# Zero-filling the y_scr tiles beyond the guaranteed minimum before the expert loop, from an SBUF block of zeros reused from the scan scratch

A Trainium2 kernel in raw Bass, reviewed for correctness before it was run.

## The reference

~~~python
import math
import jax, jax.numpy as jnp
from jax import lax
import numpy as np
D_MODEL = 1024
BATCH = 1
SEQ = 128
DEPTH = 1
DEC_BATCH = 1
DEC_SEQ = 512
PAST_LEN = 128
GRID_W = 64
D_MIX = D_MODEL
N_HEADS_A = 8
HEAD_DIM_A = 64
D_ATT = N_HEADS_A * HEAD_DIM_A
WIN_R = 8
WIN_C = 16
Q_BLOCK = 128
D_RNN = D_MODEL // 4
RG_BLOCKS = 4
RG_BLK = D_RNN // RG_BLOCKS
RG_CONV = 4
RG_C = 8.0
D_HY = D_MODEL // 4
HY_ORDER = 2
HY_CONV = 3
POS_EMB_DIM = 33
FILTER_HIDDEN = 64
N_GROUPS = 4
EXPERTS_PER_GROUP = 4
N_EXPERTS = N_GROUPS * EXPERTS_PER_GROUP
D_EXPERT = 256
TOP_K = 2
D_IN = 3 * D_ATT + 2 * D_RNN + 3 * D_HY
ALPHA = (2.0 * DEPTH) ** 0.25
OUT_SCALE = (8.0 * DEPTH) ** -0.25
LN_EPS = 1e-5
F32 = jnp.float32
kernel_name = 'hybrid_natten_rglru_hyena_hmoe_step'
def layer_norm(x, g=None, b=None):
    xf = x.astype(F32)
    mu = jnp.mean(xf, axis=-1, keepdims=True)
    var = jnp.mean(jnp.square(xf - mu), axis=-1, keepdims=True)
    y = (xf - mu) * lax.rsqrt(var + LN_EPS)
    if g is not None:
        y = y * g.astype(F32) + b.astype(F32)
    return y.astype(x.dtype)
def modulation(cond, w_mod, b_mod):
    m = jnp.einsum('...d,de->...e', jax.nn.silu(cond), w_mod) + b_mod
    return jnp.split(m, 6, axis=-1)
def depthwise_conv(x, w, b, pad_left):
    width = w.shape[0]
    L = x.shape[1]
    xp = jnp.pad(x, ((0, 0), (pad_left, width - 1 - pad_left), (0, 0)))
    y = b
    for k in range(width):
        y = y + xp[:, k:k + L] * w[k]
    return y
def split_projection(u, w_in):
    Bn, L, _ = u.shape
    z = jnp.einsum('bld,de->ble', u, w_in)
    q, k, v, xr, gate, hy = jnp.split(
        z, [D_ATT, 2 * D_ATT, 3 * D_ATT, 3 * D_ATT + D_RNN, 3 * D_ATT + 2 * D_RNN], axis=-1)
    heads = lambda t: t.reshape(Bn, L, N_HEADS_A, HEAD_DIM_A)
    return heads(q), heads(k), heads(v), xr, gate, hy
def context_attention(q, k, v):
    Bn, Lc, H, d = q.shape
    scale = d ** -0.5
    qb = q.reshape(Bn, Lc // Q_BLOCK, Q_BLOCK, H, d).transpose(1, 0, 2, 3, 4)
    def block(qi):
        s = jnp.einsum('bqhd,bkhd->bhqk', qi, k).astype(F32) * scale
        p = jax.nn.softmax(s, axis=-1).astype(v.dtype)
        return jnp.einsum('bhqk,bkhd->bqhd', p, v)
    o = lax.map(block, qb)
    return o.transpose(1, 0, 2, 3, 4).reshape(Bn, Lc, H * d)
def neighbourhood_attention(q, k, v, k_ctx, v_ctx, rpb):
    Bn, L, H, d = q.shape
    rows = L // GRID_W
    wr = min(WIN_R, rows)
    scale = d ** -0.5
    qg = q.reshape(Bn, rows, GRID_W, H, d).transpose(1, 0, 2, 3, 4)
    kg = k.reshape(Bn, rows, GRID_W, H, d)
    vg = v.reshape(Bn, rows, GRID_W, H, d)
    cols = jnp.arange(GRID_W)
    c_start = jnp.clip(cols - WIN_C // 2, 0, GRID_W - WIN_C)
    col_mask = (cols[None, :] >= c_start[:, None]) & (cols[None, :] < c_start[:, None] + WIN_C)
    dc_idx = jnp.clip(cols[None, :] - cols[:, None], -(WIN_C - 1), WIN_C - 1) + (WIN_C - 1)
    rpb_c = rpb[:, :, dc_idx]
    def row(args):
        r, qr = args
        start = jnp.clip(r - wr // 2, 0, rows - wr)
        kb = lax.dynamic_slice_in_dim(kg, start, wr, axis=1)
        vb = lax.dynamic_slice_in_dim(vg, start, wr, axis=1)
        dr_idx = start + jnp.arange(wr) - r + (WIN_R - 1)
        bias = jnp.take(rpb_c, dr_idx, axis=1).transpose(0, 2, 1, 3)
        s_lat = jnp.einsum('bqhd,bikhd->bhqik', qr, kb).astype(F32) * scale + bias.astype(F32)
        s_lat = jnp.where(col_mask[None, None, :, None, :], s_lat, -jnp.inf)
        s_ctx = jnp.einsum('bqhd,bchd->bhqc', qr, k_ctx).astype(F32) * scale
        s = jnp.concatenate([s_lat.reshape(Bn, H, GRID_W, wr * GRID_W), s_ctx], axis=-1)
        p = jax.nn.softmax(s, axis=-1).astype(v.dtype)
        p_lat = p[..., :wr * GRID_W].reshape(Bn, H, GRID_W, wr, GRID_W)
        p_ctx = p[..., wr * GRID_W:]
        return (jnp.einsum('bhqik,bikhd->bqhd', p_lat, vb)
                + jnp.einsum('bhqc,bchd->bqhd', p_ctx, v_ctx))
    o = lax.map(row, (jnp.arange(rows), qg))
    return o.transpose(1, 0, 2, 3, 4).reshape(Bn, L, H * d)
def linear_scan(a, b, h0):
    if h0 is not None:
        b = b.at[:, 0].add(a[:, 0] * h0)
    def combine(e1, e2):
        a1, b1 = e1
        a2, b2 = e2
        return a1 * a2, a2 * b1 + b2
    _, h = lax.associative_scan(combine, (a, b), axis=1)
    return h
def rglru(xr, gate, conv_w, conv_b, wa, ba, wx, bx, lam, h0):
    Bn, L, _ = xr.shape
    xc = depthwise_conv(xr, conv_w, conv_b, RG_CONV // 2)
    xb = xc.reshape(Bn, L, RG_BLOCKS, RG_BLK)
    r = jax.nn.sigmoid(jnp.einsum('blnk,enkj->eblnj', xb, wa).reshape(2, Bn, L, D_RNN)
                       + ba[:, None, None, :])
    i = jax.nn.sigmoid(jnp.einsum('blnk,enkj->eblnj', xb, wx).reshape(2, Bn, L, D_RNN)
                       + bx[:, None, None, :])
    log_a = -RG_C * r.astype(F32) * jax.nn.softplus(-lam.astype(F32))[:, None, None, :]
    a = jnp.exp(log_a)
    b = jnp.sqrt(-jnp.expm1(2.0 * log_a)) * i.astype(F32) * xc.astype(F32)[None]
    h0f = None if h0 is None else h0[:, 0].astype(F32)
    h0b = None if h0 is None else h0[:, 1].astype(F32)
    h_f = linear_scan(a[0], b[0], h0f)
    h_b = jnp.flip(linear_scan(jnp.flip(a[1], axis=1), jnp.flip(b[1], axis=1), h0b), axis=1)
    y = (h_f + h_b).astype(xr.dtype) * jax.nn.gelu(gate)
    return y, h_f, h_b
def hyena_filters(L, w1, b1, w2, b2, w3, freq, decay):
    pos = jnp.arange(L, dtype=F32)
    t = jnp.linspace(0.0, 1.0, L, dtype=F32)
    bands = (POS_EMB_DIM - 1) // 2
    f = jnp.linspace(1e-4, bands - 1, bands, dtype=F32)
    ang = (2.0 * math.pi / L) * pos[:, None] * f[None, :]
    feats = jnp.concatenate([t[:, None], jnp.cos(ang), -jnp.sin(ang)], axis=-1)
    freq = freq.astype(F32)
    h = jnp.sin(freq[0] * (feats @ w1.astype(F32) + b1.astype(F32)))
    h = jnp.sin(freq[1] * (h @ w2.astype(F32) + b2.astype(F32)))
    h = (h @ w3.astype(F32)).reshape(L, 2 * HY_ORDER, D_HY).transpose(1, 0, 2)
    window = jnp.exp(-t[None, :, None] * jnp.abs(decay.astype(F32))[:, None, :])
    return h * window
def hyena(hy, conv_w, conv_b, w1, b1, w2, b2, w3, freq, decay, skip):
    Bn, L, _ = hy.shape
    hc = depthwise_conv(hy, conv_w, conv_b, HY_CONV // 2)
    v, x1, x2 = jnp.split(hc, 3, axis=-1)
    filt = hyena_filters(L, w1, b1, w2, b2, w3, freq, decay)
    f_fwd, f_bwd = filt[:HY_ORDER], filt[HY_ORDER:]
    circ_filter = jnp.concatenate(
        [f_fwd, jnp.zeros((HY_ORDER, 1, D_HY), F32), jnp.flip(f_bwd[:, 1:], axis=1)], axis=1)
    filt_f = jnp.fft.rfft(circ_filter, axis=1)
    z = v.astype(F32)
    for n, g in enumerate((x1, x2)):
        zf = jnp.fft.rfft(z, n=2 * L, axis=1)
        conv = jnp.fft.irfft(zf * filt_f[n][None], n=2 * L, axis=1)[:, :L]
        z = g.astype(F32) * (conv + skip[n].astype(F32) * z)
    return z.astype(hy.dtype)
def hier_moe(u, wg, bg, we, be, w_gate, w_up, w_down):
    Bn, L, _ = u.shape
    g_logits = (jnp.einsum('bld,dg->blg', u, wg) + bg).astype(F32)
    g_idx = jnp.argmax(g_logits, axis=-1)
    p_group = jnp.take_along_axis(jax.nn.softmax(g_logits, axis=-1), g_idx[..., None], axis=-1)
    e_logits = (jnp.einsum('bld,de->ble', u, we) + be).astype(F32)
    e_logits = e_logits.reshape(Bn, L, N_GROUPS, EXPERTS_PER_GROUP)
    e_sel = jnp.take_along_axis(e_logits, g_idx[..., None, None], axis=2)[:, :, 0]
    top_p, top_i = lax.top_k(jax.nn.softmax(e_sel, axis=-1), TOP_K)
    top_p = top_p / jnp.sum(top_p, axis=-1, keepdims=True)
    expert_id = g_idx[..., None] * EXPERTS_PER_GROUP + top_i
    combine = jnp.sum(jax.nn.one_hot(expert_id, N_EXPERTS, dtype=F32)
                      * (p_group * top_p)[..., None], axis=-2).astype(u.dtype)
    h = jax.nn.silu(jnp.einsum('bld,edf->blef', u, w_gate)) * jnp.einsum('bld,edf->blef', u, w_up)
    return jnp.einsum('blef,ble,efd->bld', h, combine, w_down)
def setup_inputs(seed: int = 0) -> dict:
    key = jax.random.key(seed)
    keys = iter(jax.random.split(key, 64))
    def nrm(shape, scale=1.0):
        return jax.random.normal(next(keys), shape, jnp.float32) * scale
    x_prompt = nrm((BATCH, SEQ, D_MODEL))
    x_sample = nrm((DEC_BATCH, DEC_SEQ, D_MODEL))
    cache_k = nrm((DEC_BATCH, DEPTH, PAST_LEN, N_HEADS_A, HEAD_DIM_A))
    cache_v = nrm((DEC_BATCH, DEPTH, PAST_LEN, N_HEADS_A, HEAD_DIM_A))
    state_rglru = nrm((DEC_BATCH, DEPTH, 2, D_RNN), 0.5)
    c = nrm((DEC_BATCH, D_MODEL))
    c_ctx = nrm((D_MODEL,))
    w_mod = nrm((DEPTH, D_MODEL, 6 * D_MODEL), D_MODEL ** -0.5)
    b_mod = nrm((DEPTH, 6 * D_MODEL), 0.02)
    w_in = nrm((DEPTH, D_MODEL, D_IN), D_MODEL ** -0.5)
    attn_rpb = nrm((DEPTH, N_HEADS_A, 2 * WIN_R - 1, 2 * WIN_C - 1), 0.1)
    rg_conv_w = nrm((DEPTH, RG_CONV, D_RNN), RG_CONV ** -0.5)
    rg_conv_b = nrm((DEPTH, D_RNN), 0.01)
    rg_wa = nrm((DEPTH, 2, RG_BLOCKS, RG_BLK, RG_BLK), RG_BLK ** -0.5)
    rg_ba = nrm((DEPTH, 2, D_RNN), 0.01)
    rg_wx = nrm((DEPTH, 2, RG_BLOCKS, RG_BLK, RG_BLK), RG_BLK ** -0.5)
    rg_bx = nrm((DEPTH, 2, D_RNN), 0.01)
    a0 = jax.random.uniform(next(keys), (DEPTH, 2, D_RNN), jnp.float32, 0.9, 0.999)
    p = a0 ** (1.0 / RG_C)
    rg_lambda = jnp.log(p) - jnp.log1p(-p)
    hy_conv_w = nrm((DEPTH, HY_CONV, 3 * D_HY), HY_CONV ** -0.5)
    hy_conv_b = nrm((DEPTH, 3 * D_HY), 0.01)
    hy_w1 = nrm((DEPTH, POS_EMB_DIM, FILTER_HIDDEN), POS_EMB_DIM ** -0.5)
    hy_b1 = nrm((DEPTH, FILTER_HIDDEN), 0.1)
    hy_w2 = nrm((DEPTH, FILTER_HIDDEN, FILTER_HIDDEN), FILTER_HIDDEN ** -0.5)
    hy_b2 = nrm((DEPTH, FILTER_HIDDEN), 0.1)
    hy_w3 = nrm((DEPTH, FILTER_HIDDEN, 2 * HY_ORDER * D_HY), 0.1 * FILTER_HIDDEN ** -0.5)
    hy_freq = 1.0 + nrm((DEPTH, 2, FILTER_HIDDEN), 0.05)
    decay_base = jnp.linspace(math.log(100.0) / 1.5, math.log(100.0) / 0.3, D_HY, dtype=jnp.float32)
    hy_decay = decay_base * (1.0 + nrm((DEPTH, 2 * HY_ORDER, D_HY), 0.05))
    hy_skip = nrm((DEPTH, HY_ORDER, D_HY), 0.5)
    w_out = nrm((DEPTH, D_MIX, D_MODEL), OUT_SCALE * D_MIX ** -0.5)
    ln1_g = 1.0 + nrm((DEPTH, D_MODEL), 0.01)
    ln1_b = nrm((DEPTH, D_MODEL), 0.01)
    router_wg = nrm((DEPTH, D_MODEL, N_GROUPS), D_MODEL ** -0.5)
    router_bg = nrm((DEPTH, N_GROUPS), 0.01)
    router_we = nrm((DEPTH, D_MODEL, N_EXPERTS), D_MODEL ** -0.5)
    router_be = nrm((DEPTH, N_EXPERTS), 0.01)
    moe_w_gate = nrm((DEPTH, N_EXPERTS, D_MODEL, D_EXPERT), D_MODEL ** -0.5)
    moe_w_up = nrm((DEPTH, N_EXPERTS, D_MODEL, D_EXPERT), D_MODEL ** -0.5)
    moe_w_down = nrm((DEPTH, N_EXPERTS, D_EXPERT, D_MODEL), OUT_SCALE * D_EXPERT ** -0.5)
    ln2_g = 1.0 + nrm((DEPTH, D_MODEL), 0.01)
    ln2_b = nrm((DEPTH, D_MODEL), 0.01)
    return {'x_prompt': x_prompt, 'x_sample': x_sample, 'cache_k': cache_k, 'cache_v': cache_v,
            'state_rglru': state_rglru, 'c': c, 'c_ctx': c_ctx, 'w_mod': w_mod, 'b_mod': b_mod,
            'w_in': w_in, 'attn_rpb': attn_rpb, 'rg_conv_w': rg_conv_w, 'rg_conv_b': rg_conv_b,
            'rg_wa': rg_wa, 'rg_ba': rg_ba, 'rg_wx': rg_wx, 'rg_bx': rg_bx, 'rg_lambda': rg_lambda,
            'hy_conv_w': hy_conv_w, 'hy_conv_b': hy_conv_b, 'hy_w1': hy_w1, 'hy_b1': hy_b1,
            'hy_w2': hy_w2, 'hy_b2': hy_b2, 'hy_w3': hy_w3, 'hy_freq': hy_freq, 'hy_decay': hy_decay,
            'hy_skip': hy_skip, 'w_out': w_out, 'ln1_g': ln1_g, 'ln1_b': ln1_b,
            'router_wg': router_wg, 'router_bg': router_bg, 'router_we': router_we,
            'router_be': router_be, 'moe_w_gate': moe_w_gate, 'moe_w_up': moe_w_up,
            'moe_w_down': moe_w_down, 'ln2_g': ln2_g, 'ln2_b': ln2_b}
def reference(x_prompt, x_sample, cache_k, cache_v, state_rglru, c, c_ctx, w_mod, b_mod, w_in,
              attn_rpb, rg_conv_w, rg_conv_b, rg_wa, rg_ba, rg_wx, rg_bx, rg_lambda,
              hy_conv_w, hy_conv_b, hy_w1, hy_b1, hy_w2, hy_b2, hy_w3, hy_freq, hy_decay, hy_skip,
              w_out, ln1_g, ln1_b, router_wg, router_bg, router_we, router_be,
              moe_w_gate, moe_w_up, moe_w_down, ln2_g, ln2_b):
    xp = x_prompt
    xs = x_sample
    new_k, new_v, new_h = [], [], []
    for l in range(DEPTH):
        rg_p = (rg_conv_w[l], rg_conv_b[l], rg_wa[l], rg_ba[l], rg_wx[l], rg_bx[l], rg_lambda[l])
        hy_p = (hy_conv_w[l], hy_conv_b[l], hy_w1[l], hy_b1[l], hy_w2[l], hy_b2[l], hy_w3[l],
                hy_freq[l], hy_decay[l], hy_skip[l])
        moe_p = (router_wg[l], router_bg[l], router_we[l], router_be[l],
                 moe_w_gate[l], moe_w_up[l], moe_w_down[l])
        sh1, sc1, g1, sh2, sc2, g2 = modulation(c_ctx[None, None, :], w_mod[l], b_mod[l])
        u = layer_norm(xp) * (1.0 + sc1) + sh1
        q, k, v, xr, gate, hy = split_projection(u, w_in[l])
        att = context_attention(q, k, v)
        rg, h_f, h_b = rglru(xr, gate, *rg_p, None)
        hyo = hyena(hy, *hy_p)
        mix = jnp.concatenate([att, rg, hyo], axis=-1) @ w_out[l]
        xp = layer_norm(ALPHA * xp + g1 * mix, ln1_g[l], ln1_b[l])
        u = layer_norm(xp) * (1.0 + sc2) + sh2
        xp = layer_norm(ALPHA * xp + g2 * hier_moe(u, *moe_p), ln2_g[l], ln2_b[l])
        new_k.append(k)
        new_v.append(v)
        new_h.append(jnp.stack([h_f[:, -1], h_b[:, 0]], axis=1).astype(x_prompt.dtype))
        sh1, sc1, g1, sh2, sc2, g2 = modulation(c[:, None, :], w_mod[l], b_mod[l])
        u = layer_norm(xs) * (1.0 + sc1) + sh1
        q, k, v, xr, gate, hy = split_projection(u, w_in[l])
        att = neighbourhood_attention(q, k, v, cache_k[:, l], cache_v[:, l], attn_rpb[l])
        rg, _, _ = rglru(xr, gate, *rg_p, state_rglru[:, l])
        hyo = hyena(hy, *hy_p)
        mix = jnp.concatenate([att, rg, hyo], axis=-1) @ w_out[l]
        xs = layer_norm(ALPHA * xs + g1 * mix, ln1_g[l], ln1_b[l])
        u = layer_norm(xs) * (1.0 + sc2) + sh2
        xs = layer_norm(ALPHA * xs + g2 * hier_moe(u, *moe_p), ln2_g[l], ln2_b[l])
    return (xp, xs, jnp.stack(new_k, axis=1), jnp.stack(new_v, axis=1), jnp.stack(new_h, axis=1))
_drawn_inputs = setup_inputs
def setup_inputs(seed=0):
    import zlib
    import numpy as np
    out = dict(_drawn_inputs(seed))
    spreads = {}
    factors = {'cache_k': 3.07,
     'cache_v': 3.077,
     'attn_rpb': 64.0,
     'rg_conv_b': 3.495,
     'rg_ba': 47.526,
     'rg_bx': 8.0,
     'hy_conv_b': 16.206,
     'hy_freq': 3.014,
     'ln1_g': 111.826,
     'ln1_b': 106.355,
     'router_bg': 200.0,
     'router_be': 200.0,
     'ln2_g': 175.753,
     'ln2_b': 170.885,
     'state_rglru': 2.726,
     'router_wg': 7.142,
     'router_we': 8.0,
     'moe_w_gate': 7.061,
     'moe_w_up': 6.415,
     'moe_w_down': 6.373}
    for name, (base, spread) in spreads.items():
        noise = np.random.default_rng([zlib.crc32(name.encode()), seed]).standard_normal(out[name].shape)
        drawn = base * np.exp(spread * noise) if base else spread * noise
        out[name] = __import__('jax').numpy.asarray(drawn.astype(out[name].dtype))
    for name, factor in factors.items():
        out[name] = (out[name] * factor).astype(out[name].dtype)
    return out
~~~

## The kernel before

This version passed the check below.

Parts that the change does not touch are left out, as marked.

~~~python
import math
from contextlib import ExitStack
import numpy as np
import concourse.bass as bass
from concourse import mybir
P = 128
D = 1024
KT = D // P
NCTX, NLAT = 128, 512
NTOK = NCTX + NLAT
TT = NTOK // P
H, HD = 8, 64
GRID, ROWS = 64, 8
WIN_R, WIN_C = 8, 16
NHY = 256
NE, NG, EPG, FE = 16, 4, 4, 256
MAX_TILES = 26
ALPHA = 2.0 ** 0.25
LN_EPS = 1e-5
HIDDEN = 64
FEATS = 33
WPC = 256
RING = 3
NMOD1 = 16
NMOD2 = 32
BIG = 1e30
DCPAD = 63
LATW = [256, 384, 384, 256]
KEY0 = [0, 0, 1, 2]
COLOFF = [0, -16, -16, -16]
_COLS = {}
def _layout():
    at = 0
    for name, n in (("b_mod", 48), ("rg_cw", 8), ("rg_cb", 2), ("ba", 4), ("bx", 4), ("lam", 4), ("h0", 4),
                    ("hy_cw", 18), ("hy_cb", 6), ("hy_b1", 1), ("hy_b2", 1), ("freq", 2),
                    ("negt", 5), ("not0", 1), ("dc_lat", 1), ("ds_lat", 1), ("dc_ctx", 1), ("ds_ctx", 1),
                    ("iota4", 4), ("iota26", 26), ("even13", 13)):
        _COLS[name] = (at, n)
        at += n
    return at
NPAR = _layout()
def build(nc, t):
    F = mybir.dt.float32
    I32 = mybir.dt.int32
    ALU = mybir.AluOpType
    ACT = mybir.ActivationFunctionType
    AX = mybir.AxisListType
    V, S, G, T = nc.vector, nc.scalar, nc.gpsimd, nc.tensor
    ctx = ExitStack()
    with ctx:
        def sem(name):
            return ctx.enter_context(nc.semaphore(name))
        ARENA = 52900
        arena = ctx.enter_context(nc.sbuf_tensor("arena", [P, ARENA], F))
        eids = ctx.enter_context(nc.sbuf_tensor("expert_of_tile", [P, MAX_TILES], I32))
        npair = ctx.enter_context(nc.sbuf_tensor("tile_pairs", [P, 1], I32))
        slots = ctx.enter_context(nc.sbuf_tensor("slots", [P, 2 * TT], I32))
        tokid = ctx.enter_context(nc.sbuf_tensor("token_ids", [P, TT], I32))
        zeroid = ctx.enter_context(nc.sbuf_tensor("zero_ids", [P, MAX_TILES], I32))
        toks = ctx.enter_context(nc.sbuf_tensor("token_of_slot", [P, MAX_TILES], I32))
        tokc = ctx.enter_context(nc.sbuf_tensor("token_of_slot_now", [P, 2], I32))
        B = [ctx.enter_context(nc.psum_tensor(f"bank{i}", [P, 512], F)) for i in range(8)]
        class Region:
            def __init__(self, start, size):
                self.at, self.end = start, start + size
            def take(self, *dims):
                n = 1
                for d in dims:
                    n *= d
                a = arena[:, self.at:self.at + n]
                self.at += n
                assert self.at <= self.end, (self.at, self.end)
                if len(dims) == 2:
                    a = a.rearrange("p (a b) -> p a b", a=dims[0])
                elif len(dims) == 3:
                    a = a.rearrange("p (a b c) -> p a b c", a=dims[0], b=dims[1])
                return a
        base = Region(0, 1700)
        ident = base.take(P)
        upper = base.take(P)
        ones = base.take(P)
        params = base.take(NPAR)
        cond = base.take(KT, 2)
        sig = base.take(KT, 2)
        wrt = base.take(KT, NG + NE)
        brt = base.take(NG + NE)
        modc = base.take(2 * NMOD1)
        mrow_in = base.take(2 * NMOD2)
        mrow = base.take(P)
        stats = base.take(TT, 12)
        mv = base.take(TT, 2)
        rstd = base.take(TT)
        nmr = base.take(TT)
        soft = base.take(3, 40)
        sp = base.take(8, 4)
        hstate = base.take(4)
        hbias = base.take(8)
        wts = base.take(TT, 2)
        tidf = base.take(1)
        SM = base.at
        ringr = Region(SM, RING * KT * WPC)
        ring = [ringr.take(KT, WPC) for _ in range(RING)]
        MTAT = ringr.at
        UT = Region(MTAT, KT * NTOK).take(KT, NTOK)
        MT = UT
        LATE = MTAT + KT * NTOK
        xr_ = Region(LATE, TT * D)
        X = xr_.take(TT, D)
        xr2 = Region(LATE, TT * D)
        HYT = xr2.take(TT, 3 * NHY)
        GATE = xr2.take(2, NTOK)
        h1 = Region(xr_.end, 11264)
        HC = h1.take(4, 512)
        HS = h1.take(4, 512)
        HDm = h1.take(512)
        HCc = h1.take(512)
        HSc = h1.take(512)
        HDc = h1.take(512)
        RT = h1.take(4, 2, NTOK)
        h2 = Region(xr_.end, 11264)
        BM = [h2.take(4, 384) for _ in range(2)]
        masks = h2.take(256 + 384 + 256)
        TS = [h2.take(512) for _ in range(2)]
        PR = [h2.take(512) for _ in range(2)]
        PTs = [h2.take(512) for _ in range(2)]
        OS = [h2.take(512) for _ in range(2)]
        f1 = Region(h1.end, 11532)
        EV = f1.take(TT, 512)
        OD = f1.take(TT, 512)
        WN = f1.take(D)
        HF = f1.take(NTOK)
        FA = f1.take(NTOK)
        FB = f1.take(NTOK)
        feats = f1.take(NTOK)
        decay = f1.take(D)
        w3 = f1.take(D)
        w1 = f1.take(HIDDEN)
        w2 = f1.take(HIDDEN)
        NXR = NTOK + 6
        f2 = Region(h1.end, 11532)
        VC = arena[:, f2.at:f2.at + 4 * NTOK].rearrange("p (a b) -> p a b", a=4)
        ZA = f2.take(TT, NHY)
        ZB = f2.take(TT, NHY)
        YA = f2.take(TT, NHY)
        YB = f2.take(TT, NHY)
        VT = f2.take(TT, 512)
        KTt = f2.take(4, NTOK)
        XRP = f2.take(2, NXR)
        NK = XRP.rearrange("p a b -> p (a b)")[:, 0:512]
        q_ = Region(f1.end, 20000)
        NHP = NTOK + 4
        qh = Region(q_.at, 4 * NHP)
        HYP = [qh.take(NHP) for _ in range(2)]
        HYC = [qh.take(NHP) for _ in range(2)]
        QT = q_.take(4, NTOK)
        q_.at = qh.end
        cKT = q_.take(4, P)
        cV = q_.take(512)
        XC = q_.take(2, NXR - 3)
        dft = q_.take(5504)
        Cm = dft[:, 0:2048].rearrange("p (a b) -> p a b", a=4)
        Sm = dft[:, 2048:4096].rearrange("p (a b) -> p a b", a=4)
        Sf = dft[:, 4096:4608].rearrange("p (a b) -> p a b", a=4)
        Si = dft[:, 4608:5120]
        Cc = dft[:, 5120:5248]
        Sfc = dft[:, 5248:5376]
        Sic = dft[:, 5376:5504]
        skip = q_.take(512)
        rgw = q_.take(8, P)
        assert q_.at <= ARENA, q_.at
        wor = Region(ARENA - 4 * KT * WPC, 4 * KT * WPC)
        wo = [wor.take(KT, WPC) for _ in range(4)]
        assert wor.end - 4 * KT * WPC >= qh.end + 2 * 512
        moe = Region(ARENA - 4 * KT * WPC, 4 * KT * WPC)
        xg = [moe.take(D) for _ in range(2)]
        xgT = [moe.take(KT, P) for _ in range(2)]
        hh = [moe.take(2, FE) for _ in range(2)]
        hT = [moe.take(2, P) for _ in range(2)]
        yy = [moe.take(D) for _ in range(2)]
        late = Region(LATE, ARENA - 4 * KT * WPC - LATE)
        X1 = late.take(TT, D)
        g2b = late.take(2, D)
        l2g = late.take(D)
        l2b = late.take(D)
        LO = late.take(TT, 20)
        OG, LT, LG, ES, O1, O2 = (late.take(TT, 4) for _ in range(6))
        GM, L1, M1, M2, DL = (late.take(TT) for _ in range(5))
        E44, E1, E2 = (late.take(TT, 4, 4) for _ in range(3))
        MH, SL, SX = (late.take(TT, NE) for _ in range(3))
        TC, TI = (late.take(NE) for _ in range(2))
        EI = late.take(MAX_TILES, NE)
        EJ = late.take(MAX_TILES)
        lateA = late.at
        g1b = late.take(2, D)
        l1g = late.take(D)
# ... lines 196 to 200 left out
        wdn1 = late.take(2, D)
        last_ = Region(lateA, late.at - lateA)
        ga = last_.take(TT, D)
        gb = last_.take(TT, D)
# ... lines 205 to 284 left out
        ot_ev = sem("ot_ev")
        ld_late = sem("ld_late")
        ld_x1 = [sem(f"ld_x1_{i}") for i in range(TT)]
        mix_mm = sem("mix_mm")
        mix_ev = sem("mix_ev")
        l1_var = sem("l1_var")
        l1_std = sem("l1_std")
        l1b_var = sem("l1b_var")
        l1b_std = sem("l1b_std")
        u2_rdy = sem("u2_rdy")
        u2_st = sem("u2_st")
        u2t_mm = sem("u2t_mm")
        u2t_ev = sem("u2t_ev")
        lg_mm = sem("lg_mm")
        gexp_in = sem("gexp_in")
        gexp = sem("gexp")
        pexp_in = sem("pexp_in")
        pexp = sem("pexp")
        onehot = sem("onehot")
        rank_mm = sem("rank_mm")
        slots_rdy = sem("slots_rdy")
        tokc_rdy = sem("tokc_rdy")
        zero_st = sem("zero_st")
        scat = sem("scat")
        tok_in = sem("tok_in")
        wgu_in = [sem("wgu_in0"), sem("wgu_in1")]
        wdn_in = [sem("wdn_in0"), sem("wdn_in1")]
        xg_in = [sem("xg_in0"), sem("xg_in1")]
        xt_mm = sem("xt_mm")
        gu_mm = sem("gu_mm")
        th_rdy = sem("th_rdy")
        h_rdy = sem("h_rdy")
        ht_mm = sem("ht_mm")
        ht_ev = sem("ht_ev")
        dn_mm = sem("dn_mm")
        y_st = [sem("y_st0"), sem("y_st1")]
        y_all = sem("y_all")
        ga_in = [sem(f"ga_in{i}") for i in range(TT)]
        l2_var = sem("l2_var")
        l2_std = sem("l2_std")
        fin_rdy = sem("fin_rdy")
        out_st = sem("out_st")
        k_st = sem("k_st")
        modc_in = sem("modc_in")
        sp_in = sem("sp_in")
        sp_exp = sem("sp_exp")
        eo_win = sem("eo_win")
        xhat_in = sem("xhat_in")
        sk_rdy = sem("sk_rdy")
        mask_in = sem("mask_in")
        l1_xhat = sem("l1_xhat")
        l1b_xhat = sem("l1b_xhat")
        x1_rdy = sem("x1_rdy")
        ld_g2 = sem("ld_g2")
        l1_nmr = sem("l1_nmr")
        l1b_nmr = sem("l1b_nmr")
        l2_nmr = sem("l2_nmr")
        l2_xhat = sem("l2_xhat")
        xt_evA = sem("xt_evA")
        xt_evB = sem("xt_evB")
        y_evA = sem("y_evA")
        y_evB = sem("y_evB")
        hg_rdy = sem("hg_rdy")
        rg_fin = sem("rg_fin")
        wo_in = sem("wo_in")
        pool_turn = sem("pool_turn")
        mod_scr, u2_scr, tok_scr, y_scr = t["mod_scr"], t["u2_scr"], t["tok_scr"], t["y_scr"]
        hy0, xr0, gate0, q0, k0, v0 = 2048, 1536, 1792, 0, 512, 1024
        pieces = [("w_mod", WPC * i) for i in range(8)]
        pieces += [("w_in", hy0), ("w_in", hy0 + 256), ("w_in", hy0 + 512), ("w_in", xr0), ("w_in", gate0),
                   ("w_in", q0), ("w_in", q0 + 256), ("w_in", k0), ("w_in", k0 + 256),
                   ("w_in", v0), ("w_in", v0 + 256)]
        pieces += [("w_mod", 2048 + WPC * i) for i in range(16)]
        def wait_used(eng, p):
            if p < 8:
                eng.wait_ge(piece_used, p + 1)
            elif p < 19:
                eng.wait_ge(proj_mm, 2 * (p - 8) + 2)
            else:
                eng.wait_ge(piece_used, 8 + p - 18)
        block = ctx.enter_context(nc.Block())
        @block.sync
        def _(eng):
            for i in range(TT):
                eng.dma_start(X[:, i, :], t["x"][i * P:(i + 1) * P, :]).then_inc(ld_x[i], 16)
            for n, (name, c0) in enumerate(pieces):
                if n >= RING:
                    wait_used(eng, n - RING)
                eng.dma_start(ring[n % RING][:, :, :],
                              t[name].rearrange("(k p) n -> p k n", p=P)[:, :, c0:c0 + WPC]
                              ).then_inc(ring_in[n % RING], 16)
            eng.wait_ge(hyo_mm, 2)
            eng.wait_ge(rg_fin, 1)
            for p in range(4):
                eng.dma_start(wo[p], t["w_out"].rearrange("(k p) n -> p k n", p=P)[:, :, p * WPC:(p + 1) * WPC]
                              ).then_inc(wo_in, 16)
            eng.wait_ge(ot_ev, 5)
            eng.wait_ge(hyo_ev, 4)
            eng.wait_ge(k_st, 48)
            for i in range(TT):
                eng.dma_start(X1[:, i, :], t["x"][i * P:(i + 1) * P, :]).then_inc(ld_x1[i], 16)
            eng.wait_ge(mix_mm, 2 * TT)
            eng.wait_ge(slots_rdy, 2)
            np_ = eng.value_load(npair[0:1, 0:1], min_val=1, max_val=MAX_TILES // 2)
            with eng.Fori(0, np_) as i:
                for j in range(2):
                    e = eng.value_load(eids[0:1, bass.ds(i * 2 + j, 1)], min_val=0, max_val=NE - 1)
                    row = eng.snap(e * D)
                    rowd = eng.snap(e * FE)
                    free = eng.snap(i * 2 + j + 1)
                    eng.wait_ge(gu_mm, free)
                    eng.dma_start(wgu[j][:, :, 0:FE],
                                  t["moe_w_gate"][bass.ds(row, D), :].rearrange("(k p) n -> p k n", p=P)
                                  ).then_inc(wgu_in[j], 16)
                    eng.dma_start(wgu[j][:, :, FE:2 * FE],
                                  t["moe_w_up"][bass.ds(row, D), :].rearrange("(k p) n -> p k n", p=P)
                                  ).then_inc(wgu_in[j], 16)
                    eng.wait_ge(dn_mm, free)
                    eng.dma_start(wdn[j][:, :, :],
                                  t["moe_w_down"][bass.ds(rowd, FE), :].rearrange("(k p) n -> p k n", p=P)
                                  ).then_inc(wdn_in[j], 16)
            for i in range(TT):
                eng.wait_ge(fin_rdy, i + 1)
                eng.dma_start(t["y"][i * P:(i + 1) * P, :], X1[:, i, :]).then_inc(out_st, 16)
            eng.wait_ge(out_st, 16 * TT)
        @block.gpsimd
        def _(eng):
            count = {}
            def after(s, v=1):
                count[s] = count.get(s, 0) + v
                eng.wait_ge(s, count[s])
            def step(ins):
                ins.then_inc(po, 1)
                after(po)
            step(G.memset(zeroid[:, :], 0))
            for c in range(2):
                for a, b in ((0, 1), (1 + NCTX, 3 + NCTX), (NHP - 1, NHP)):
                    step(G.memset(HYP[c][:, a:b], 0.0))
            eng.sem_inc(pads, 1)
            eng.dma_start(tok_scr.rearrange("(p a) b -> p (a b)", p=P), zeroid[:, :]).then_inc(zero_st, 16)
            eng.wait_ge(spec_ev, 12)
            for c in range(2):
                for a, b in ((0, 2), (2 + NCTX, 5 + NCTX), (NXR - 1, NXR)):
                    step(G.memset(XRP[:, c, a:b], 0.0))
            eng.sem_inc(pads, 1)
            g3 = XRP[:, :, 0:NTOK]
            eng.wait_ge(proj_lat, 10)
            eng.wait_ge(proj_ctx, 10)
            eng.wait_ge(xc_rdy, 1)
            step(G.tensor_tensor(g3, GATE[:, :, :], GATE[:, :, :], ALU.mult))
            step(G.tensor_scalar(g3, g3, 0.044715, 1.0, ALU.mult, ALU.add))
            G.tensor_tensor(g3, g3, GATE[:, :, :], ALU.mult).then_inc(gel_in, 1)
            after(gel_in)
            eng.wait_ge(gel_th, 1)
            step(G.tensor_scalar(g3, g3, 1.0, None, ALU.add))
            G.tensor_tensor(GATE[:, :, :], GATE[:, :, :], g3, ALU.mult).then_inc(gel_in, 1)
            after(gel_in)
            eng.wait_ge(ld_attn, 16 * 4)
            for o in range(2):
                for ft in range(5):
                    eng.wait_ge(z_ev, 5 * o + ft + 1)
                    ya, yb, za, zb = ycols(ft)
                    step(G.tensor_tensor(ya, ya, za, ALU.subtract))
                    G.tensor_tensor(yb, yb, zb, ALU.add).then_inc(y_rdy, 1)
                    after(y_rdy)
                eng.wait_ge(y_rdy, 5 * o + 5)
                for tt in range(TT):
                    if o == 1:
                        eng.wait_ge(z_next, 5)
                    G.tensor_tensor(skz(tt), HYT[:, tt, 0:NHY], skip[:, o * NHY:(o + 1) * NHY], ALU.mult
                                    ).then_inc(sk_rdy, 1)
                    after(sk_rdy)
            moff = [0, 256, 256, 640]
            for g in range(8):
                b = g // 2
                nk = LATW[b]
                if g == 0:
                    eng.wait_ge(rg_out, 2)
                    eng.wait_ge(y_rdy, 10)
                    eng.dma_start(masks, t["masks"]).then_inc(mask_in, 16)
                    eng.wait_ge(mask_in, 16)
                if g >= 2:
                    eng.wait_ge(s_read, 8 + 4 * (g - 1))
                for h in range(4):
                    head = 4 * (g % 2) + h
                    src = bass.AP(t["rpb"].tensor, head * ROWS * DCPAD * 8 + (COLOFF[b] + 16) * 8,
                                  [[8, 16], [DCPAD * 8, ROWS], [1, nk]])
                    eng.dma_start(BM[g % 2][:, h, 0:nk], src).then_inc(bm_in[g % 2], 16)
                eng.wait_ge(bm_in[g % 2], 64 * (g // 2 + 1))
                for h in range(4):
                    step(G.tensor_tensor(BM[g % 2][:, h, 0:nk], BM[g % 2][:, h, 0:nk],
                                         masks[:, moff[b]:moff[b] + nk], ALU.add))
                eng.sem_inc(bm_rdy, 1)
            for i in range(TT):
                c = 0 if i == 0 else 1
                eng.wait_ge(l1_xhat, i + 1)
                if i == 0:
                    eng.wait_ge(ld_late, 16 * 11)
                step(G.tensor_tensor(X1[:, i, :], X1[:, i, :], l1g, ALU.mult))
                G.tensor_tensor(X1[:, i, :], X1[:, i, :], l1b, ALU.add).then_inc(x1_rdy, 1)
                after(x1_rdy)
                eng.wait_ge(l1b_xhat, i + 1)
                step(G.tensor_tensor(U2[:, i, :], U2[:, i, :], sc2b[:, c, :], ALU.mult))
                G.tensor_tensor(U2[:, i, :], U2[:, i, :], sh2b[:, c, :], ALU.add).then_inc(u2_rdy, 1)
                after(u2_rdy)
                eng.wait_ge(u2_rdy, i + 1)
                eng.dma_start(u2_scr[i * P:(i + 1) * P, :], U2[:, i, :]).then_inc(u2_st, 16)
            eng.wait_ge(slots_rdy, 2)
            eng.wait_ge(zero_st, 16)
            for i in range(TT):
                for s in range(2):
                    eng.indirect_dma_start(tok_scr, bass.IndirectOffsetOnAxis(ap=slots[:, 2 * i + s:2 * i + s + 1], axis=0),
                                           tokid[:, i:i + 1], None).then_inc(scat, 16)
            eng.wait_ge(scat, 32 * TT)
            eng.dma_start(toks[:, :], tok_scr.rearrange("(a p) b -> p (a b)", p=P),
                          allow_slow_non_contiguous=True).then_inc(tok_in, 16)
            eng.wait_ge(tok_in, 16)
            eng.wait_ge(u2_st, 16 * TT)
            np_ = eng.value_load(npair[0:1, 0:1], min_val=1, max_val=MAX_TILES // 2)
            with eng.Fori(0, np_) as i:
                for j in range(2):
                    free = eng.snap(i * 2 + j + 1)
                    eng.wait_ge(xt_mm, free)
                    eng.sem_inc(pool_turn, 1)
                    G.tensor_copy(tokc[:, j:j + 1], toks[:, bass.ds(i * 2 + j, 1)]).then_inc(tokc_rdy, 1)
                    eng.wait_ge(tokc_rdy, free)
                    eng.sem_inc(pool_turn, 1)
                    eng.indirect_dma_start(xg[j][:, :], None, u2_scr,
                                           bass.IndirectOffsetOnAxis(ap=tokc[:, j:j + 1], axis=0)).then_inc(xg_in[j], 16)
            total = eng.snap(np_ * 16 + 16)
            eng.wait_ge(y_st[0], total)
            eng.sem_inc(y_all, 1)
            eng.wait_ge(y_st[1], total)
            eng.sem_inc(y_all, 1)
            for i in range(TT):
                for s, dst in enumerate((ga, gb)):
                    eng.indirect_dma_start(dst[:, i, :], None, y_scr,
                                           bass.IndirectOffsetOnAxis(ap=slots[:, 2 * i + s:2 * i + s + 1], axis=0)
                                           ).then_inc(ga_in[i], 16)
            for i in range(TT):
                eng.wait_ge(l2_xhat, i + 1)
                step(G.tensor_tensor(X1[:, i, :], X1[:, i, :], l2g, ALU.mult))
                G.tensor_tensor(X1[:, i, :], X1[:, i, :], l2b, ALU.add).then_inc(fin_rdy, 1)
                after(fin_rdy)
        @block.scalar
        def _(eng):
# ... lines 531 to 682 left out
                if m == 21:
                    rg_root(1)
            for i in range(TT):
                eng.wait_ge(v_mm, i + 1)
                S.activation(VT[:, i, :], B[1 + i % 4][:, :], ACT.Copy).then_inc(v_ev, 1)
                after(v_ev)
            eng.wait_ge(nk_mm, 1)
            eng.wait_ge(gel_in, 2)
            S.activation(NK, B[1][:, :], ACT.Copy).then_inc(nk_ev, 1)
            after(nk_ev)
            eng.wait_ge(nk_ev, 1)
            eng.dma_start(t["new_k"], NK).then_inc(k_st, 16)
            eng.wait_ge(v_ev, TT)
            eng.dma_start(t["new_v"], VT[:, 0, :]).then_inc(k_st, 16)
            eng.wait_ge(rg_fin, 1)
            eng.dma_start(t["new_state"], hstate).then_inc(k_st, 16)
            eng.wait_ge(mr_mm, 1)
            S.activation(mrow[0:64, :], B[1][0:64, 0:P], ACT.Copy).then_inc(mr_ev, 1)
            after(mr_ev)
            eng.wait_ge(mr_ev, 1)
            eng.dma_start(mod_scr, mrow[0:64, :]).then_inc(mr_st, 16)
            for c in range(2):
                eng.wait_ge(hyo_mm, c + 1)
                step(S.activation(MT[:, 6 + c, NCTX:NTOK], B[3 + c][:, :], ACT.Copy))
                S.activation(MT[:, 6 + c, 0:NCTX], B[5 + c][:, 0:NCTX], ACT.Copy).then_inc(hyo_ev, 2)
                after(hyo_ev, 2)
            def ot_copy(blk):
                eng.wait_ge(ot_mm, blk + 1)
                src = B[6 + blk % 2]
                if blk == 0:
                    S.activation(MT[:, 0:4, 0:NCTX], src[:, :].rearrange("p (k c) -> p k c", k=4), ACT.Copy
                                 ).then_inc(ot_ev, 1)
                    after(ot_ev)
                else:
                    for k in range(4):
                        last = S.activation(
                            MT[:, k, NCTX:NTOK].rearrange("p (r c) -> p c r", r=ROWS)[:, 16 * (blk - 1):16 * blk, :],
                            src[:, k * P:(k + 1) * P].rearrange("p (c r) -> p c r", r=ROWS)[:, ::-1, :], ACT.Copy)
                    last.then_inc(ot_ev, 1)
                    after(ot_ev)
            for u in range(40 + 1):
                if u < 40:
                    w = P if u < 8 else LATW[(u - 8) // 8] + P
                    eng.wait_ge(mx_rdy, u + 1)
                    if u >= 2:
                        eng.wait_ge(pt_mm, u - 1)
                    S.activation(PR[u % 2][:, 0:w], TS[u % 2][:, 0:w], ACT.Exp, bias=soft[:, 0, u:u + 1],
                                 accum_out=soft[:, 1, u:u + 1]).then_inc(p_rdy, 1)
                    after(p_rdy)
                if u >= 1:
                    q = u - 1
                    w = P if q < 8 else LATW[(q - 8) // 8] + P
                    eng.wait_ge(pt_mm, q + 1)
                    if q >= 2:
                        eng.wait_ge(pv_mm, q - 1)
                    S.activation(PTs[q % 2][:, 0:w], B[2 + q % 2][:, 0:w], ACT.Copy).then_inc(pt_ev, 1)
                    after(pt_ev)
                    if q % 8 == 7 and q >= 15:
                        ot_copy(q // 8 - 1)
            ot_copy(4)
            eng.wait_ge(mr_st, 16)
            eng.wait_ge(ot_ev, 5)
            eng.wait_ge(hyo_ev, 4)
            eng.wait_ge(k_st, 48)
            for dst, name in ((l1g, "ln1_g"), (l1b, "ln1_b"), (l2g, "ln2_g"), (l2b, "ln2_b")):
                eng.dma_start(dst, t[name].partition_broadcast(P)).then_inc(ld_late, 16)
            ms = mod_scr.rearrange("(m a c) n -> m c a n", a=KT, c=2)
            for m, dst in ((0, g1b), (1, sh2b), (2, sc2b), (3, g2b)):
                for c in range(2):
                    if m == 3 and c == 1:
                        break
                    eng.dma_start(dst[:, c, :].rearrange("p (a n) -> p a n", a=KT),
                                  ms[m, c, :, :].partition_broadcast(P)).then_inc(ld_late, 16)
            eng.dma_start(g2b[:, 1, :].rearrange("p (a n) -> p a n", a=KT),
                          ms[3, 1, :, :].partition_broadcast(P)).then_inc(ld_g2, 16)
            def u2t_copy(i):
                for b in range(2):
                    eng.wait_ge(u2t_mm, 2 * i + b + 1)
                    S.activation(U2T[:, 4 * b:4 * b + 4, i * P:(i + 1) * P],
                                 B[4 + b][:, :].rearrange("p (a b) -> p a b", a=4), ACT.Copy).then_inc(u2t_ev, 1)
                    after(u2t_ev)
            for i in range(TT):
                eng.wait_ge(l1_var, i + 1)
                S.activation(rstd[:, i:i + 1], rstd[:, i:i + 1], ACT.Sqrt).then_inc(l1_std, 1)
                after(l1_std)
                eng.wait_ge(l1_nmr, i + 1)
                S.activation(X1[:, i, :], X1[:, i, :], ACT.Identity, scale=rstd[:, i:i + 1], bias=nmr[:, i:i + 1]
                             ).then_inc(l1_xhat, 1)
                after(l1_xhat)
                eng.wait_ge(l1b_var, i + 1)
                S.activation(rstd[:, i:i + 1], rstd[:, i:i + 1], ACT.Sqrt).then_inc(l1b_std, 1)
                after(l1b_std)
                eng.wait_ge(l1b_nmr, i + 1)
                S.activation(U2[:, i, :], X1[:, i, :], ACT.Identity, scale=rstd[:, i:i + 1], bias=nmr[:, i:i + 1]
                             ).then_inc(l1b_xhat, 1)
                after(l1b_xhat)
                if i >= 2:
                    u2t_copy(i - 2)
            u2t_copy(3)
            u2t_copy(4)
            eng.wait_ge(gexp_in, 1)
            S.activation(LG, LG, ACT.Exp).then_inc(gexp, 1)
            after(gexp)
            eng.wait_ge(pexp_in, 1)
            S.activation(DL, DL, ACT.Exp).then_inc(pexp, 1)
            after(pexp)
            eng.sem_inc(y_st[0], 16)
            eng.sem_inc(y_st[1], 16)
            eng.sem_inc(ht_ev, 1)
            eng.sem_inc(y_evA, 2)
            eng.wait_ge(slots_rdy, 2)
            np_ = eng.value_load(npair[0:1, 0:1], min_val=1, max_val=MAX_TILES // 2)
            with eng.Fori(0, np_) as i:
                for j in range(2):
                    xt_done = eng.snap(i * 2 + j + 3)
                    one = eng.snap(i * 2 + j + 1)
                    eng.wait_ge(xt_mm, xt_done)
                    eng.wait_ge(gu_mm, one)
                    S.activation(xgT[j][:, 0:4, :], B[2 * j][:, :].rearrange("p (a b) -> p a b", a=4), ACT.Copy
                                 ).then_inc(xt_evA, 1)
                for j in range(2):
                    done = eng.snap(i * 2 + j + 3)
                    one = eng.snap(i * 2 + j + 1)
                    eng.wait_ge(gu_mm, done)
                    eng.wait_ge(ht_mm, one)
                    S.activation(hh[j][:, 0, :], B[4 + j][:, 0:FE], ACT.Tanh, scale=0.5).then_inc(th_rdy, 1)
                for j in range(2):
                    done = eng.snap(i * 2 + j + 3)
                    one = eng.snap(i * 2 + j + 1)
                    st = eng.snap(i * 16 + 16)
                    row = eng.snap((i * 2 + j) * P)
                    eng.wait_ge(ht_mm, done)
                    eng.wait_ge(dn_mm, one)
                    S.activation(hT[j][:, :, :], B[6][:, 0:2 * P].rearrange("p (a b) -> p a b", a=2), ACT.Copy
                                 ).then_inc(ht_ev, 1)
                    eng.wait_ge(dn_mm, done)
                    eng.wait_ge(y_st[j], st)
                    S.activation(yy[j][:, 0:512], B[2 * j][:, :], ACT.Copy).then_inc(y_evA, 1)
                    eng.wait_ge(y_evA, done)
                    eng.wait_ge(y_evB, done)
                    eng.dma_start(y_scr[bass.ds(row, P), :], yy[j][:, :]).then_inc(y_st[j], 16)
            for i in range(TT):
                eng.wait_ge(l2_var, i + 1)
                S.activation(rstd[:, i:i + 1], rstd[:, i:i + 1], ACT.Sqrt).then_inc(l2_std, 1)
                after(l2_std)
                eng.wait_ge(l2_nmr, i + 1)
                S.activation(X1[:, i, :], X1[:, i, :], ACT.Identity, scale=rstd[:, i:i + 1], bias=nmr[:, i:i + 1]
                             ).then_inc(l2_xhat, 1)
                after(l2_xhat)
        @block.tensor
        def _(eng):
            mm = T.matmul
            eng.wait_ge(ld_filt, 16 * 5)
            eng.wait_ge(ld_small, 16 * 8)
            for layer in range(2):
                if layer:
                    eng.wait_ge(filt_sin, 1)
                w = w2[0:HIDDEN, :] if layer else w1[0:FEATS, :]
                x = HF[0:HIDDEN, :] if layer else feats[0:FEATS, :]
                mm(B[2 * layer][0:HIDDEN, :], w, x[:, NCTX:NTOK], start=True, stop=True)
                mm(B[2 * layer + 1][0:HIDDEN, 0:NCTX], w, x[:, 0:NCTX], start=True, stop=True).then_inc(filt_mm, 1)
            eng.wait_ge(filt_sin, 2)
            for i in range(TT):
                if i >= 2:
                    eng.wait_ge(eo_win, i - 1)
                for c in range(2):
                    last = mm(B[4 + 2 * (i % 2) + c][:, :], HF[0:HIDDEN, i * P:(i + 1) * P],
                              w3[0:HIDDEN, 512 * c:512 * (c + 1)], start=True, stop=True)
                last.then_inc(h3_mm, 1)
            eng.wait_ge(ld_dft, 16)
            eng.wait_ge(eo_rdy, TT)
# ... lines 854 to 1105 left out
            eng.wait_ge(slots_rdy, 2)
            np_ = eng.value_load(npair[0:1, 0:1], min_val=1, max_val=MAX_TILES // 2)
            with eng.Fori(0, np_) as i:
                for j in range(2):
# ... lines 1110 to 1146 left out
        def _(eng):
# ... lines 1148 to 1321 left out
            eng.wait_ge(proj_mm, 22)
            V.tensor_copy(MT[:, 4:6, :], XC[:, :, 0:NTOK]).then_inc(rg_fin, 1)
            after(rg_fin)
            for o in range(2):
                for ft in range(5):
# ... lines 1327 to 1457 left out
            for s, e in enumerate((E1, E2)):
                step(tt_(SX, SL, e.rearrange("p t g j -> p t (g j)"), ALU.mult))
                step(V.tensor_reduce(L1, SX, AX.X, ALU.add))
                step(V.tensor_copy(slots[:, s:2 * TT:2], L1))
            i26 = params[:, _COLS["iota26"][0]:_COLS["iota26"][0] + MAX_TILES]
            step(tt_(EI, TI.unsqueeze(1).to_broadcast([P, MAX_TILES, NE]),
                      i26.unsqueeze(2).to_broadcast([P, MAX_TILES, NE]), ALU.is_le))
            step(V.tensor_reduce(EJ, EI, AX.X, ALU.add))
            step(ts_(EJ, EJ, float(NE - 1), None, ALU.min))
# ... lines 1467 to 1475 left out
            eng.wait_ge(slots_rdy, 2)
            np_ = eng.value_load(npair[0:1, 0:1], min_val=1, max_val=MAX_TILES // 2)
            with eng.Fori(0, np_) as i:
                for j in range(2):
# ... lines 1480 to 1549 left out
def kernel(**inputs):
# ... lines 1551 to 1562 left out
    rep = lambda v: np.tile(np.asarray(v, f32)[None, :], (P, 1))
    parts = {
# ... lines 1565 to 1571 left out
        "dc_ctx": (2 - first) / (2 * NCTX), "ds_ctx": 2 * (1 - first) / (2 * NCTX),
        "iota4": rep(np.arange(4) + 64), "iota26": rep(np.arange(MAX_TILES)), "even13": rep(2 * np.arange(13)),
    }
    params = np.concatenate([parts[n].astype(f32) for n in _COLS], 1)
    assert params.shape[1] == NPAR
    rgw = np.zeros((P, 8, P), f32)
    for g, w in enumerate((a["rg_wa"][0], a["rg_wx"][0])):
# ... lines 1579 to 1605 left out
    for name, v in host.items():
        v = np.ascontiguousarray(v)
        arrays["in_" + name] = v
        t[name] = nc.dram_tensor("in_" + name, v.shape, mybir.dt.from_np(v.dtype), kind="ExternalInput").ap()
    F = mybir.dt.float32
    outs = {"y": (NTOK, D), "new_k": (P, H * HD), "new_v": (P, H * HD), "new_state": (P, 4)}
    for name, shape in outs.items():
        t[name] = nc.dram_tensor("out_" + name, shape, F, kind="ExternalOutput").ap()
    for name, shape, dt in (("mod_scr", (64, P), F), ("u2_scr", (NTOK, D), F), ("y_scr", (MAX_TILES * P, D), F),
                            ("tok_scr", (MAX_TILES * P, 1), mybir.dt.int32)):
        t[name] = nc.dram_tensor(name, shape, dt, kind="Internal").ap()
    build(nc, t)
# ... lines 1618 to 1622 left out
~~~

## The change

The expert loop writes only as many 128-row tiles of y_scr as the routing needs, so the rest of that DRAM scratch was never written. At least 2·640/128 = 10 tiles are always needed, so tiles 10 to 25 are now filled with zeros beforehand. GpSimd clears a 1024-column block at the end of the h1 region once the recurrence is finished with it. The sync queue then stores that block sixteen times, and two new semaphores keep the memset ahead of the stores, and the stores ahead of the reuse of the block and ahead of the expert outputs.

~~~diff
--- before.py
+++ after.py
@@ -13,8 +13,9 @@
 GRID, ROWS = 64, 8
 WIN_R, WIN_C = 8, 16
 NHY = 256
 NE, NG, EPG, FE = 16, 4, 4, 256
+MIN_TILES = 2 * NTOK // P
 MAX_TILES = 26
 ALPHA = 2.0 ** 0.25
 LN_EPS = 1e-5
 HIDDEN = 64
@@ -123,8 +124,10 @@
         TS = [h2.take(512) for _ in range(2)]
         PR = [h2.take(512) for _ in range(2)]
         PTs = [h2.take(512) for _ in range(2)]
         OS = [h2.take(512) for _ in range(2)]
+        assert h2.at + D <= h1.end
+        ZERO = arena[:, h1.end - D:h1.end]
         f1 = Region(h1.end, 11532)
         EV = f1.take(TT, 512)
         OD = f1.take(TT, 512)
         WN = f1.take(D)
@@ -345,8 +348,10 @@
         y_evA = sem("y_evA")
         y_evB = sem("y_evB")
         hg_rdy = sem("hg_rdy")
         rg_fin = sem("rg_fin")
+        yz_rdy = sem("yz_rdy")
+        yz_st = sem("yz_st")
         wo_in = sem("wo_in")
         pool_turn = sem("pool_turn")
         mod_scr, u2_scr, tok_scr, y_scr = t["mod_scr"], t["u2_scr"], t["tok_scr"], t["y_scr"]
         hy0, xr0, gate0, q0, k0, v0 = 2048, 1536, 1792, 0, 512, 1024
@@ -377,11 +382,15 @@
             eng.wait_ge(rg_fin, 1)
             for p in range(4):
                 eng.dma_start(wo[p], t["w_out"].rearrange("(k p) n -> p k n", p=P)[:, :, p * WPC:(p + 1) * WPC]
                               ).then_inc(wo_in, 16)
+            eng.wait_ge(yz_rdy, 1)
+            for k in range(MIN_TILES, MAX_TILES):
+                eng.dma_start(y_scr[k * P:(k + 1) * P, :], ZERO).then_inc(yz_st, 16)
             eng.wait_ge(ot_ev, 5)
             eng.wait_ge(hyo_ev, 4)
             eng.wait_ge(k_st, 48)
+            eng.wait_ge(yz_st, 16 * (MAX_TILES - MIN_TILES))
             for i in range(TT):
                 eng.dma_start(X1[:, i, :], t["x"][i * P:(i + 1) * P, :]).then_inc(ld_x1[i], 16)
             eng.wait_ge(mix_mm, 2 * TT)
             eng.wait_ge(slots_rdy, 2)
@@ -460,8 +469,10 @@
                 nk = LATW[b]
                 if g == 0:
                     eng.wait_ge(rg_out, 2)
                     eng.wait_ge(y_rdy, 10)
+                    eng.wait_ge(rg_fin, 1)
+                    G.memset(ZERO, 0.0).then_inc(yz_rdy, 1)
                     eng.dma_start(masks, t["masks"]).then_inc(mask_in, 16)
                     eng.wait_ge(mask_in, 16)
                 if g >= 2:
                     eng.wait_ge(s_read, 8 + 4 * (g - 1))
@@ -743,8 +754,9 @@
             eng.wait_ge(mr_st, 16)
             eng.wait_ge(ot_ev, 5)
             eng.wait_ge(hyo_ev, 4)
             eng.wait_ge(k_st, 48)
+            eng.wait_ge(yz_st, 16 * (MAX_TILES - MIN_TILES))
             for dst, name in ((l1g, "ln1_g"), (l1b, "ln1_b"), (l2g, "ln2_g"), (l2b, "ln2_b")):
                 eng.dma_start(dst, t[name].partition_broadcast(P)).then_inc(ld_late, 16)
             ms = mod_scr.rearrange("(m a c) n -> m c a n", a=KT, c=2)
             for m, dst in ((0, g1b), (1, sh2b), (2, sc2b), (3, g2b)):
@@ -785,8 +797,9 @@
             after(gexp)
             eng.wait_ge(pexp_in, 1)
             S.activation(DL, DL, ACT.Exp).then_inc(pexp, 1)
             after(pexp)
+            eng.wait_ge(yz_st, 16 * (MAX_TILES - MIN_TILES))
             eng.sem_inc(y_st[0], 16)
             eng.sem_inc(y_st[1], 16)
             eng.sem_inc(ht_ev, 1)
             eng.sem_inc(y_evA, 2)
~~~

## The check

The check is the build for the chip, then a run in the instruction-level simulator with its race detector on. The run must end, and the outputs must be finite and agree with the reference within bounds. The ways it can end:

A. it passes
B. a data race: two accesses to the same memory (SBUF, PSUM or DRAM) that nothing orders, a PSUM bank conflict among them
C. a semaphore race: a wait that different increments can meet, or an increment or clear that is not ordered with a wait and can change what the wait sees
D. deadlock or hang: instructions wait on each other for ever, whether the build finds the cycle, the simulator stops, or the run times out
E. NaN or inf turns up in an output or on the way
F. wrong values: finite, but they differ from the reference by more than the check allows
G. a read of memory that was never written or still holds another tile's data, or an access out of bounds
H. the build refuses the kernel: no space, an operand or instruction that the hardware rules do not allow, or a check of the builder such as low-precision accumulation
I. the chip stops the program with an error

## The review, before the run

**Placement of ZERO.** h1 is 2048+2048+4·512+5120 = 11264 columns, exactly full. `arena[:, h1.end - D:h1.end]` is therefore the last 1024 columns of RT: RT[3,0,256:640] and RT[3,1,:]. h2 takes 3072+896+4·1024 = 8064, so 8064+1024 ≤ 11264 and the new assert holds. BM, masks, TS, PR, PTs and OS stay clear of ZERO. f1 and f2 begin at h1.end and do not overlap it. xr2 ends where h1 starts.

**Earlier users of those columns.** RT belongs to the recurrence. GpSimd waits `rg_out` 2, `y_rdy` 10 and the new `eng.wait_ge(rg_fin, 1)` before the memset. Vector raises `rg_fin` on its copy of the finished XC into MT, after the scans that use RT. The shown GpSimd code names no RT operand. This is the least trusted place: `skz(tt)` and parts of the vector and scalar streams are not shown. If `skz` lived in RT[3], vector could still be reading it for order 1 after `y_rdy` 10. Its 1280 columns also fit ZA or ZB, which are free once y is formed. The line `eng.wait_ge(y_rdy, 5 * o + 5)` just before its writes fits that reuse.

**Memset to stores.** `G.memset(ZERO, 0.0).then_inc(yz_rdy, 1)` signals on completion, and sync waits `yz_rdy` 1 before its first store. GpSimd does not wait itself, but touches these columns again only after the late loads. The memset does not use `po`, so the `after` counts remain right.

**Stores to reuse of the block.** The late region starts at LATE, and ZERO lies at offsets 15360 to 16384 from it. With the visible sizes, l1g ends at 13487, so ZERO falls beneath the constants and buffers after it. Scalar waits `yz_st` 256 before every `ld_late` DMA. Sync waits the same before the X1 loads. Vector's LN1 work and U2 follow from those loads. The expert weight loads come later in sync's own stream. wo starts at 44708, while ZERO ends at 28878.

**Counts.** MAX_TILES − MIN_TILES = 16 stores at 16 each makes 256, and every wait asks for 256. The Trainium skill's page "DMA: Bandwidth & Descriptors" says only the full count proves data has landed. Waiting for the total of all sixteen satisfies that on a shared semaphore. `bm_in` already reaches 256, so the value is not new. Both new semaphores have one kind of increment.

**DRAM order.** Stores to y_scr tiles 10..25 finish before scalar passes `yz_st`, hence before its `y_st` seeds and its y_scr stores in the loop. The final gathers wait both `y_st` totals, which include those seeds. Tiles 0..9 are always written by the loop: 1280 assignments need at least ten tiles, so npair ≥ 5.

**Deadlock.** Sync issues all ring pieces and w_out before waiting `yz_rdy`. GpSimd needs none of sync's later loads to reach g == 0. `rg_fin` precedes the hyena loop in vector's stream, so it adds no cycle. Scalar waits only after attention, when GpSimd is past the memset.

**Shapes and build.** Both sides of the store are [128, 1024] fp32. GpSimd writes SBUF only. Two more semaphores are a small addition; visible names and arrays come to roughly eighty.

**Numerics.** Valid slots gather loop-written rows; the zeros change no selected value. PSUM use is unchanged.

Chances: A 0.81, B 0.08, C 0.02, D 0.02, E 0.01, F 0.02, G 0.01, H 0.02, I 0.01.

Forecast: A

## The result

The version passed the check.

## An earlier try

An earlier version of this change failed with a data race:

~~~text
RaceCondition: Single-core race (core 0)
WRITE(arena) without proper synchronization with prior op READ(arena) that updates yz_st to 256, but this WRITE only waited on yz_st >= 0. Both are SDMA packets (numbered per (queue, engine) ring, over the whole run, in the order their producers registered them): prior is packets on HWDGE queue of SP (qSPDynamicHW) engines 0,1,2,3,4,5,6,7,8,9,10,11,12,13,14,15 (#59 on engine 0); current is packets on HWDGE queue of Activation (qActDynamicHW) engines 0,1,2,3,4,5,6,7,8,9,10,11,12,13,14,15 (#28 on engine 0): different DMA queues, and nothing but a waited semaphore orders packets across queues. Re [cut]
Prior Instruction I-146 :  SP DMACopy out=[dt.float32@y_scr_set+3276800:[[1024, 128], [1, 1024]]] in=[dt.float32@arena_set+27854:[[52900, 128], [1, 1024]]] queue=qSPDynamicHW mode=Copy oob_is_err=True cce_op=AluOpType.bypass single_packet=False ant_dge_precooked=True  update:S[yz_st]+=16
[cut]
~~~

From that version to this one:

~~~diff
--- before.py
+++ after.py
@@ -749,18 +749,19 @@
                     S.activation(PTs[q % 2][:, 0:w], B[2 + q % 2][:, 0:w], ACT.Copy).then_inc(pt_ev, 1)
                     after(pt_ev)
                     if q % 8 == 7 and q >= 15:
                         ot_copy(q // 8 - 1)
             ot_copy(4)
             eng.wait_ge(mr_st, 16)
             eng.wait_ge(ot_ev, 5)
             eng.wait_ge(hyo_ev, 4)
             eng.wait_ge(k_st, 48)
+            eng.wait_ge(yz_st, 16 * (MAX_TILES - MIN_TILES))
             for dst, name in ((l1g, "ln1_g"), (l1b, "ln1_b"), (l2g, "ln2_g"), (l2b, "ln2_b")):
                 eng.dma_start(dst, t[name].partition_broadcast(P)).then_inc(ld_late, 16)
             ms = mod_scr.rearrange("(m a c) n -> m c a n", a=KT, c=2)
             for m, dst in ((0, g1b), (1, sh2b), (2, sc2b), (3, g2b)):
                 for c in range(2):
                     if m == 3 and c == 1:
                         break
                     eng.dma_start(dst[:, c, :].rearrange("p (a n) -> p a n", a=KT),
                                   ms[m, c, :, :].partition_broadcast(P)).then_inc(ld_late, 16)
~~~

## Which parts matter

Each of these was run through the same check:

- the change without its part at lines 464 to 464 (from `eng.dma_start(masks, t["masks"]).then_inc(mask_in, 16)`) of the kernel before: deadlocked ("DeadlockException: Deadlock detected! / simulate(): machine quiescent with 40 timeline(s) still parked — deadlock: /   core 0 I-131: parked on SemWait { wait: SyncWait { sync_type: semaphore, id: 252, ant_name: Some("yz_rdy"), wait_mode: sem_ge_imm, wait_value: Some(1), wait_reg: None }, receive_overhead_ns: 0 }")
- the change without its part at lines 747 to 789 (from `for dst, name in ((l1g, "ln1_g"), (l1b, "ln1_b"), (l2g, "ln2_g"), (l2b`) of the kernel before: failed with a data race ("RaceCondition: Single-core race (core 0) / WRITE(arena) without proper synchronization with prior op READ(arena) that updates yz_st to 256, but this WRITE only waited on yz_st >= 0. Both are SDMA packets (numbered per (queue, engine) ring, over the whole run, in the order their producers registered them): prior is packets on HWDGE queue of SP (qSPDynamicHW) engines 0,1,2,3,4,5,6,7,8,9,10,11,12,13,14,15 (#59 on engine 0); current is packets on HWDGE queue of Activation (qActDynamicHW) engines 0,1,2,3,4,5,6,7,8,9,10,11,12,13,14,15 (#28 on engine 0): differ")

## Why

The change passed. It adds sixteen DRAM stores on the sync queue, all reading one borrowed SBUF block. The risk is the next owner of that block.

**The block against the late constants.** The tool message of the earlier try gives the source as `arena_set+27854` with 1024 columns, so ZERO is columns 27854 to 28877. That lies 15360 columns past LATE (12494). By the visible sizes, `l1g` ends at offset 13487 of the late region. ZERO therefore falls among the buffers taken after it, in lines partly left out. Some of these are filled by scalar's own DMA queue.

What orders them is scalar's `eng.wait_ge(yz_st, 16 * (MAX_TILES - MIN_TILES))` in front of the `ld_late` loads. The waits that stood there before, on `mr_st`, `ot_ev`, `hyo_ev` and `k_st`, say nothing about sync's stores.

The earlier try lacked only this line and raced. A scalar-queue write met the read by the store that brings `yz_st` to 256. That store's destination, `y_scr_set+3276800`, is row 3200, tile 25, the last of the sixteen. Leaving out both scalar waits gave the same race. In the earlier try sync already waited for 256, but sync's wait does not hold back scalar's queue.

**The count.** MAX_TILES − MIN_TILES is 26 − 10 = 16 stores at 16 each, which is 256. All waits ask for 256. A smaller number could be met while stores were still reading; that was not run.

**Zeros before stores.** `G.memset(ZERO, 0.0).then_inc(yz_rdy, 1)` is the only increment of `yz_rdy`. Sync waits for it before the first store. With the GpSimd lines removed, sync stayed parked on `yz_rdy` 1, since nothing else raises it. In the full version GpSimd reaches the memset without needing any load that sync issues after that wait, so there is no cycle.

**Recurrence scratch before the memset.** The block is the tail of RT. GpSimd waits `rg_out` 2, `y_rdy` 10 and `rg_fin` 1 first. Vector raises `rg_fin` before its hyena loop. The run removed the `rg_fin` wait and the memset together, so it does not show whether the wait alone is needed.

**The fill against the expert results.** Loop stores to `y_scr` come later in scalar's stream than the first wait for 256. The zeros in tiles 10 to 25 therefore land before any result does.

**Values.** 1280 assignments need at least ten tiles, so the loop always writes tiles 0 to 9. The gathers read assigned slots only. The version without the fill also passed, so the check did not depend on the zeros.

**Not settled.** The second scalar wait, before the `y_st` seeds, follows the first in the same stream and adds no order by code reading; it was not removed alone. X1 occupies offsets 0 to 5119 of the late region, outside ZERO. Sync's wait before the X1 loads can thus guard only later writers, such as sync's expert weight loads or work released by `ld_x1`, where these touch ZERO; the lines that would show it are partly left out. Whether it is still needed was not run.

## On a chip

No run on a chip is shown, so the pass says nothing measured about timing there. The skill page on DMA bandwidth and descriptors says only the full semaphore count means all data has landed, and the code waits for the total of all sixteen stores, so by that page the order after those stores should carry over.

## The review in hindsight

The forecast was right, and the step that decided it was "Scalar waits `yz_st` 256 before every `ld_late` DMA". The earlier try and one of the part-removed runs both race without that wait. The review placed ZERO at the right columns; its end at 28878 agrees with the offset in the tool message.

The review named the unseen `skz(tt)` and RT users as the least trusted place, which was fair for code not shown; the pass shows no fault there. The runs show that the order against the late constants rested on scalar's wait, which the review named correctly in one sentence. It listed sync's wait before the X1 loads without saying that X1 itself lies outside ZERO, and did not notice that the second scalar wait follows the first in the same stream.

## What to carry to other kernels

When a change borrows a dead block of SBUF as a DMA source, work out its columns and list every later owner of them, including DMAs on other queues. Each queue that writes there needs its own ordering after the last read; a wait on the issuing queue does not by itself hold back another. If many transfers in flight together share one semaphore, wait for the total of all of them. A new wait also needs an increment that does not depend on anything issued behind that wait.
